# A change to a kernel

A Trainium2 kernel in raw Bass. Each change is traced through the code before it is run; then its result is given, and at the end why.

## The inputs

From the reference program:

~~~python
D_MODEL = 1024
BATCH = 1
SEQ = 256
DEPTH = 2
GRID_W = 64
CTX_LEN = 256
N_MIXERS = 2
EPS = 1e-6
N_MOD = 6
M_HEADS = 8
M_DK = 64
M_DV = 128
M_CHUNK = 64
M_CONV = 3
M_F_BIAS = 3.5
H_HEADS = 8
H_DK = 128
H_DV = 128
H_CHUNK = 32
FFN_HIDDEN = 2816
N_EXPERTS = 8
TOP_K = 2
EXPERT_HIDDEN = 2816
F32 = jnp.float32
kernel_name = 'hybrid_mlstm_hgrn2_moe_dit'
_drawn_inputs = setup_inputs
def setup_inputs(seed: int = 0) -> dict:
    key = jax.random.key(seed)
    keys = jax.random.split(key, 24)
    D = D_MODEL
    n_even = (DEPTH + 1) // 2
    n_odd = DEPTH // 2
    m_in = 2 * M_HEADS * M_DK + 2 * M_HEADS * M_DV + 4 * M_HEADS
    h_in = 3 * H_HEADS * H_DK + 2 * H_HEADS * H_DV
    def nrm(k, shape, scale):
        return jax.random.normal(k, shape, jnp.float32) * scale
    gate_offset = jnp.tile(jnp.array([0.0, M_F_BIAS, 0.0, M_F_BIAS], jnp.float32)[:, None], (1, M_HEADS))
    return {
        'x': nrm(keys[0], (BATCH, SEQ, D), 1.0),
        'c': nrm(keys[1], (BATCH, D), 1.0),
        'ctx': nrm(keys[2], (BATCH, CTX_LEN, D), 1.0),
        'c_ctx': nrm(keys[3], (D,), 1.0),
        'mod_w': nrm(keys[4], (DEPTH, D, N_MOD * D), 0.5 * D ** -0.5),
        'mod_b': nrm(keys[5], (DEPTH, N_MOD * D), 0.02),
        'norm_g': 1.0 + nrm(keys[6], (DEPTH, 4, D), 0.1),
        'm_w_in': nrm(keys[7], (n_even, D, m_in), D ** -0.5),
        'm_b_gate': gate_offset + nrm(keys[8], (n_even, 4, M_HEADS), 0.5),
        'm_w_conv': nrm(keys[9], (n_even, M_CONV, 2 * M_HEADS * M_DK), M_CONV ** -0.5),
        'm_g_head': 1.0 + nrm(keys[10], (n_even, M_HEADS * M_DV), 0.1),
        'm_w_out': nrm(keys[11], (n_even, M_HEADS * M_DV, D), (M_HEADS * M_DV) ** -0.5),
        'h_w_in': nrm(keys[12], (n_odd, D, h_in), D ** -0.5),
        'h_b_f': nrm(keys[13], (n_odd, 2, H_HEADS * H_DK), 0.1),
        'h_lb_raw': nrm(keys[14], (n_odd, 2, H_HEADS * H_DK), 1.0),
        'h_g_head': 1.0 + nrm(keys[15], (n_odd, H_HEADS * H_DV), 0.1),
        'h_w_out': nrm(keys[16], (n_odd, H_HEADS * H_DV, D), (H_HEADS * H_DV) ** -0.5),
        'f_w_gu': nrm(keys[17], (n_even, D, 2 * FFN_HIDDEN), D ** -0.5),
        'f_w_down': nrm(keys[18], (n_even, FFN_HIDDEN, D), FFN_HIDDEN ** -0.5),
        'e_w_router': nrm(keys[19], (n_odd, D, N_EXPERTS), D ** -0.5),
        'e_b_router': nrm(keys[20], (n_odd, N_EXPERTS), 0.01),
        'e_w_gu': nrm(keys[21], (n_odd, N_EXPERTS, D, 2 * EXPERT_HIDDEN), D ** -0.5),
        'e_w_down': nrm(keys[22], (n_odd, N_EXPERTS, EXPERT_HIDDEN, D), EXPERT_HIDDEN ** -0.5),
    }
def setup_inputs(seed=0):
    import zlib
    import numpy as np
    out = dict(_drawn_inputs(seed))
    spreads = {}
    factors = {'h_b_f': 2.876, 'e_b_router': 8.0}
    for name, (base, spread) in spreads.items():
        noise = np.random.default_rng([zlib.crc32(name.encode()), seed]).standard_normal(out[name].shape)
        drawn = base * np.exp(spread * noise) if base else spread * noise
        out[name] = jnp.asarray(drawn.astype(out[name].dtype))
    for name, factor in factors.items():
        out[name] = (out[name] * factor).astype(out[name].dtype)
    return out
~~~

## The kernel

This version passes the check below. Parts that the changes do not touch are left out, as marked.

~~~python
from contextlib import ExitStack
import concourse.bass as bass
from concourse import mybir
from concourse.alu_op_type import AluOpType as ALU
F32 = mybir.dt.float32
F32R = mybir.dt.float32r
I32 = mybir.dt.int32
U8 = mybir.dt.uint8
ACT = mybir.ActivationFunctionType
AX = mybir.AxisListType
P = 128
D = 1024
KD = D // P
CTX, LAT = 256, 256
T = CTX + LAT
NT = T // P
HALF = 512
EPS = 1e-6
N_MOD = 6
HEADS = 8
DV = 128
M_DK = 64
# ... lines 23 to 34 left out
RING = 2
SLOT = KD * HALF
# ... lines 37 to 41 left out
E_UP_UNITS = tuple((pair, side, sum(E_CHUNKS[pair][:u]), m)
# ... lines 43 to 55 left out
        self.engine, self.sem, self.n = engine, sem, 0
# ... lines 57 to 106 left out
    for first in range(0, FC, F_GROUP):
# ... lines 108 to 118 left out
    for first in (D, 0, 4 * D):
# ... lines 120 to 125 left out
class Background:
# ... lines 127 to 202 left out
    def take(self, dve, q, n, bank):
# ... lines 204 to 206 left out
        if self.is_gate(q):
# ... lines 208 to 210 left out
            self.nc.vector.tensor_tensor(gate, gate, k.ps[:, bank, :], ALU.mult).then_inc(self.taken, 1)
        else:
            j0, j1 = streams[0], streams[-1] + 1
            self.nc.vector.tensor_copy(k.mod_cols[:, m, :, j0:j1],
                                       k.ps[:, bank, 0:2 * KD].rearrange("p (c j) -> p c j", j=2)[:, :, j0:j1]).then_inc(self.taken, 1)
# ... lines 216 to 219 left out
class SideVector:
# ... lines 221 to 238 left out
    def multiply(self, act, n):
# ... lines 240 to 244 left out
        self.nc.scalar.activation(self.product, self.slots[c % 2], ACT.Copy, scale=self.k.c_cols[:, c, j:j + 1]).then_inc(self.scaled, 1)
# ... lines 246 to 261 left out
    def take(self, dve, bank):
        dve.wait_ge(self.summed, 1)
        self.nc.vector.tensor_copy(self.k.mod_cols[:, self.m, :, :],
                                   self.k.ps[:, bank, 0:2 * KD].rearrange("p (c j) -> p c j", j=2)).then_inc(self.taken, 1)
# ... lines 266 to 272 left out
def opening(k):
# ... lines 274 to 285 left out
    rows = k.ex[0:2, 2 * D:3 * D].rearrange("p (b n) -> p b n", b=2)
    staged = [x.rearrange("p (c n) -> p c n", c=KD) for x in k.first_units]
    with nc.Block() as block:
# ... lines 289 to 305 left out
        def _(pool):
# ... lines 307 to 314 left out
            pool.iota(iota_i[:, 0:384], pattern=[[1, 384]], base=0, channel_multiplier=0).then_inc(iota_made, 1)
            pool.iota(iota_i[:, 384:400], pattern=[[0, 2], [1, 8]], base=8, channel_multiplier=0).then_inc(iota_made, 1)
# ... lines 317 to 327 left out
        def _(act):
# ... lines 329 to 344 left out
            def copy_row(n):
# ... lines 346 to 348 left out
                nc.scalar.activation(rows[0:2, n % 2, :], k.ps[0:2, 2 + n % 2, :], ACT.Copy).then_inc(row_copied, 1)
# ... lines 350 to 416 left out
        def _(dve):
# ... lines 418 to 424 left out
            nc.vector.tensor_tensor(k.lb_exp[:, :], k.lb_raw[:, :], k.lb_raw[:, :], ALU.subtract).then_inc(lb_ready, 1)
# ... lines 426 to 473 left out
def norm_in(k, name, which, tiles, column_major=False, u_cols=None):
# ... lines 475 to 478 left out
    t0, t1 = tiles[0], tiles[-1] + 1
# ... lines 480 to 487 left out
    with nc.Block() as block:
# ... lines 489 to 503 left out
        def _(dve):
            dve.wait_ge(root, 1)
            nc.vector.reciprocal(k.rstd[:, t0:t1], k.rms[:, t0:t1]).then_inc(recip, 1)
# ... lines 507 to 524 left out
def residual_scalar(k, act, r, tiles, copies, summed=None):
    nc = k.nc
    if copies:
        for n, i in enumerate(tiles):
            act.wait_ge(r.ready, r.ready_value(i, 0))
            nc.scalar.activation(k.tok[:, i, 0:HALF], k.ps[:, r.bank(i, 0), :], ACT.Copy).then_inc(r.copied_a, 1)
# ... lines 531 to 540 left out
def residual_vector(k, dve, r, tiles, which, copies):
    nc = k.nc
    if copies:
        for n, i in enumerate(tiles):
            dve.wait_ge(r.ready, r.ready_value(i, 1))
            nc.vector.tensor_copy(k.tok[:, i, HALF:D], k.ps[:, r.bank(i, 1), :]).then_inc(r.copied_b, 1)
# ... lines 547 to 553 left out
def residual_sems(k, name, bank, ready_value):
    r = Names()
    r.bank, r.ready_value = bank, ready_value
# ... lines 557 to 559 left out
class TileTail:
    def __init__(self, k, name, gate, norm, banks, u, column_major, t0=0):
# ... lines 562 to 565 left out
        self.links, self.t0 = 0, t0
# ... lines 567 to 574 left out
    def squares_of_resid(self, act, i):
        k = self.k
        act.wait_ge(self.added, i - self.t0 + 1)
        self.nc.scalar.activation(k.tok[:, i, :], k.resid[:, i, :], ACT.Square, accum_out=k.ssq2[:, i:i + 1]).then_inc(self.squared2, 1)
        act.wait_ge(self.squared2, i - self.t0 + 1)
        self.nc.scalar.activation(k.rms2[:, i:i + 1], k.ssq2[:, i:i + 1], ACT.Sqrt, bias=k.eps[:, 0:1], scale=1.0 / D).then_inc(self.root2, 1)
    def normalize(self, act, i):
        k = self.k
        act.wait_ge(self.recip2, i - self.t0 + 1)
        self.nc.scalar.activation(k.tok[:, i, :], k.resid[:, i, :], ACT.Copy, scale=k.rstd2[:, i:i + 1]).then_inc(self.normed, 1)
    def into_resid(self, dve, i, parts):
        k, nc = self.k, self.nc
        dve.wait_ge(self.root, i - self.t0 + 1)
# ... lines 588 to 597 left out
    def reciprocal(self, dve, i):
        k = self.k
        dve.wait_ge(self.root2, i - self.t0 + 1)
        self.nc.vector.reciprocal(k.rstd2[:, i:i + 1], k.rms2[:, i:i + 1]).then_inc(self.recip2, 1)
    def turn(self, pe, i):
        k = self.k
        pe.wait_ge(self.normed, i - self.t0 + 1)
# ... lines 605 to 614 left out
    def shifted_by_scalar(self, act, j):
        k = self.k
        act.wait_ge(self.turned, 2 * j + 2 - self.t0)
# ... lines 618 to 621 left out
    def shifted_by_vector(self, dve, j):
        k = self.k
        dve.wait_ge(self.turned, 2 * j + 2 - self.t0)
# ... lines 625 to 628 left out
class Pieces:
    def __init__(self, k, name, u0, kinds, jobs, ready, high, low, u_raw=None, late=None, order=None, behind=None):
        self.nc, self.s, self.u0, self.kinds, self.jobs, self.ready = k.nc, k.stream, u0, kinds, jobs, ready
        self.high, self.low, self.u_raw = high, low, u_raw
# ... lines 633 to 648 left out
    def parts(self, p):
        high, low = self.late[p] if p in self.late else (self.high[p % 2], self.low[p % 2])
# ... lines 651 to 655 left out
    def split_high(self, act, p):
# ... lines 657 to 662 left out
        self.nc.scalar.activation(self.parts(p)[0], self.raw(p), ACT.Copy).then_inc(self.high_done, 1)
    def split_low(self, dve, p):
# ... lines 665 to 667 left out
        high, low = self.parts(p)
        self.nc.vector.tensor_tensor(low, self.raw(p), high.bitcast(F32), ALU.subtract).then_inc(self.low_done, 1)
    def split_u_high(self, act):
        for c in range(KD):
            self.nc.scalar.activation(self.k.u_high[:, c, :], self.u_raw[:, c, :], ACT.Copy).then_inc(self.u_high_done, 1)
            if c in (1, 3):
                self.split_high(act, c // 2)
    def split_u_low(self, dve):
        for c in range(KD):
            dve.wait_ge(self.u_high_done, c + 1)
            self.nc.vector.tensor_tensor(self.k.u_low[:, c, :], self.u_raw[:, c, :], self.k.u_high[:, c, :].bitcast(F32),
                                         ALU.subtract).then_inc(self.u_low_done, 1)
            if c in (1, 3):
                self.split_low(dve, c // 2)
def mlstm_in(k):
# ... lines 683 to 696 left out
    with nc.Block() as block:
# ... lines 698 to 717 left out
        def _(pe):
# ... lines 719 to 758 left out
            for r in range(24):
# ... lines 760 to 768 left out
                if r == 18:
                    for n, bank in enumerate((5, 6, 7, 0)):
                        bg.sum(pe, 0, n, bank, 0)
# ... lines 772 to 774 left out
                if r == 20:
                    pe.wait_ge(scan_ready, 1)
                    for q, src in enumerate((k.scan_a, k.scan_a_rev, k.scan_e, k.scan_e_rev)):
# ... lines 778 to 782 left out
        def _(act):
# ... lines 784 to 790 left out
            def copy(r):
                if r < 8:
                    act.wait_ge(conv_done, r + 1)
                    nc.scalar.activation(k.qk[:, r, :], pre[:, (r % 2) * HALF:(r % 2 + 1) * HALF], ACT.Silu).then_inc(job_copied, 1)
                elif r < 16:
                    i, half = r % 4, (r - 8) // 4
                    act.wait_ge(job_ready, r + 1)
                    nc.scalar.activation(k.vaug[:, i, 4 * half:4 * half + 4, 0:DV],
                                         k.ps[:, 1 + r % 4, :].rearrange("p (h d) -> p h d", h=4), ACT.Copy).then_inc(job_copied, 1)
# ... lines 800 to 830 left out
        def _(dve):
# ... lines 832 to 840 left out
            def scan_sums():
# ... lines 842 to 844 left out
                chain.link(nc.vector.scalar_tensor_tensor(out=t, in0=z, scalar=0.0, in1=t, op0=ALU.min, op1=ALU.subtract))
                chain.link(nc.vector.tensor_tensor_scan(z, t, k.zeros[0:16, :], 0.0, ALU.add, ALU.add))
                chain.link(nc.vector.scalar_tensor_tensor(out=i_sum, in0=k.ps[0:16, 6, :], scalar=k.gate_bias[0:16, 0:1],
                                                          in1=z, op0=ALU.add, op1=ALU.subtract))
# ... lines 849 to 879 left out
            for r in range(18, 24):
                w.split_low(dve, r + 2)
                if r == 18:
                    for n, bank in enumerate((5, 6, 7, 0)):
                        bg.take(dve, 0, n, bank)
# ... lines 885 to 891 left out
SEEN = {0: [(0, 4), (1, 4), (2, 4), (3, 4)], 1: [(0, 4), (0, 4), (2, 3), (2, 4)]}
SOURCES = {0: [[0], [0, 1], [0, 1, 2], [0, 1, 2, 3]], 1: [[0, 1], [1], [0, 1, 2, 3], [0, 1, 3]]}
def head_sums(k, first, end):
    return k.head_sum.rearrange("p (i h) -> p i h", h=HEADS)[:, :, first:end]
def scale_heads(k, engine, n, i, first, end):
    heads = k.tok[:, i, first * DV:end * DV].rearrange("p (h c) -> p h c", c=DV)
    scales = k.head_sum[:, n * HEADS + first:n * HEADS + end].unsqueeze(2).to_broadcast([P, end - first, DV])
# ... lines 899 to 903 left out
def mlstm_heads(k):
    nc = k.nc
    scored, spread, weighed, probs = k.sem("a_scored"), k.sem("a_spread"), k.sem("a_weighed"), k.sem("a_probs")
# ... lines 907 to 909 left out
    decay = k.ex[:, 0:4 * HALF].rearrange("p (s t) -> p s t", s=NT)
    part = k.ex[:, 4 * HALF:6 * HALF].rearrange("p (b t) -> p b t", b=2)
    turns = 2 * HEADS
    V_STEP, V_FIRST = 171, (5 * HALF, 6 * HALF + 345)
    flat_ps = k.ps.rearrange("p b n -> p (b n)")
    def value_of(d, i):
        at = V_FIRST[d] + i * V_STEP
        return flat_ps[:, at:at + DV + 1]
    def values_of(d, first, n):
        own = value_of(d, 0)
# ... lines 920 to 925 stand in the diff
        def _(sp):
# ... lines 927 to 936 stand in the diff
                for j in range(NT):
                    bank, col = score_cols(j)
                    t0 = 0 if j < 2 else 256
                    last = nc.tensor.matmul(k.ps[:, bank, col + t0:col + T], k.qk[base:base + 64, 4 + h // 2, j * P:(j + 1) * P],
                                            k.qk[base:base + 64, h // 2, t0:T], start=True, stop=True)
                last.then_inc(scored, 1)
            def spread_m(n):
                h, d = n // 2, n % 2
                if n >= 2:
# ... lines 946 to 951 left out
            def values(n):
# ... lines 953 to 956 left out
                for i in (0, 1, 2, 3) if d == 0 else (1, 2, 3, 0):
# ... lines 958 to 960 left out
                    for m, j in enumerate(js):
# ... lines 962 to 974 left out
                    values(n - 1)
            values(turns - 1)
        @block.scalar
        def _(act):
            def squares_of(h):
                act.wait_ge(added, h + 1)
                if h >= 2:
                    act.wait_ge(squares, NT * (h - 1))
                for i in range(NT):
# ... lines 984 to 989 stand in the diff
                nc.scalar.activation(k.m_high[0:16, d, :], src[0:16, :], ACT.Copy).then_inc(m_split, 1)
            for n in range(turns):
                h, d = n // 2, n % 2
                if n >= 5 and n % 2:
                    squares_of((n - 5) // 2)
                act.wait_ge(spread, n + 1)
                for j in range(NT):
                    t0, t1 = (x * P for x in SEEN[d][j])
                    if n:
# ... lines 999 to 1004 stand in the diff
            nc.scalar.activation(sums, sums, ACT.Sqrt, bias=k.eps[:, 0:1], scale=1.0 / DV).then_inc(rooted, 1)
        @block.vector
        def _(dve):
            chain = Chain(dve, own)
            for d, src in enumerate((k.scan_m, k.scan_m_rev)):
                dve.wait_ge(m_split, 2 * d + 2)
                nc.vector.tensor_tensor(k.m_low[0:16, d, :], src[0:16, :], k.m_high[0:16, d, :].bitcast(F32), ALU.subtract).then_inc(m_split, 1)
            def weigh(n):
                h, d = n // 2, n % 2
                dve.wait_ge(scored, h + 1)
                if n >= 2:
                    dve.wait_ge(turn_done, n - 1)
                for j in range(NT):
                    t0, t1 = (x * P for x in SEEN[d][j])
                    bank, col = score_cols(j)
                    dve.wait_ge(weighed, 4 * n + j + 1)
                    nc.vector.scalar_tensor_tensor(out=prob[:, n % 2, j, t0:t1], in0=k.ps[:, bank, col + t0:col + t1],
                                                   scalar=SHIFT, in1=decay[:, j, t0:t1], op0=ALU.mult,
                                                   op1=ALU.mult).then_inc(probs, 1)
            def finish(n):
                h, d = n // 2, n % 2
                dve.wait_ge(turn_done, n + 1)
                out_den, out_values = values_of(d, DV, 1).rearrange("p i c -> p (i c)"), values_of(d, 0, DV)
                den = k.den[:, n % 2, :]
                chain.link(nc.vector.tensor_tensor(den, out_den, k.e_cols[:, :, 8 * d + h], ALU.max))
                chain.link(nc.vector.scalar_tensor_tensor(out=den, in0=out_den, scalar=-1.0, in1=den,
                                                          op0=ALU.mult, op1=ALU.max))
                chain.link(nc.vector.reciprocal(den, den))
                if n >= 2:
# ... lines 1034 to 1043 stand in the diff
            chain.link(nc.vector.reciprocal(sums, sums))
            scale_all(k, nc.vector, 0, 4)
        @block.gpsimd
        def _(pool):
            def add(h):
                pool.wait_ge(summed, 2 * h + 2)
                hv = k.tok[:, :, h * DV:(h + 1) * DV]
                pool.tensor_tensor(hv, part[:, 0, :].rearrange("p (i c) -> p i c", i=NT),
                                   part[:, 1, :].rearrange("p (i c) -> p i c", i=NT), ALU.add).then_inc(added, 1)
            pool.memset(k.zero_rows, 0.0).then_inc(zeros_made, 1)
            for n in range(turns):
                d = n % 2
                pool.wait_ge(probs, 4 * n + 4)
                flat = k.u_area[:, d * NT * T:(d + 1) * NT * T]
                diag = bass.AP(flat.tensor, flat.offset, [list(flat.ap[0]), [T + P, NT], [1, P]])
                sign = 1 if d == 0 else -1
                pool.affine_select(out=diag, in_=diag, compare_op=ALU.is_ge, fill=0.0, base=0,
# ... lines 1061 to 1063 left out
            add(HEADS - 1)
def mixer_out(k, name, unit, tiles, gain0, gate_of, column_major, heads_scaled, u_next, vector=None):
    nc, s, u0 = k.nc, k.stream, k.plan[unit]
    n_t = len(tiles)
    t0 = tiles[0]
# ... lines 1069 to 1071 left out
    tail = TileTail(k, name + "_tail", 0, 1, k.ps.rearrange("p (b j t) n -> p j b t n", b=2, j=2), u_next, False, t0)
    late = {4 + q: tuple(k.late_rows[:, n * W_PIECE:(n + 1) * W_PIECE] for n in (2 * q, 2 * q + 1)) for q in range(2)}
    bg, scaled = k.bg, k.sem(name + "_scaled")
    w = Pieces(k, name, u0, ["rows"] * 2, [range(n_t), range(n_t, 2 * n_t)], first_half, k.out_parts[:2], k.out_parts[2:], late=late,
               order={4: 2, 5: 3, 6: 0, 7: 1}, behind={6: 2, 7: 3})
    width = n_t * P
    col0 = t0 * P
    sums_of = lambda n: k.head_sum[:, n * HEADS + 4:(n + 1) * HEADS]
    split_behind = (0, 2, 5, 7)
    h_cols = k.big[:, 0:KD * T].rearrange("p (c t) -> p c t", c=KD)
    with nc.Block() as block:
# ... lines 1083 to 1096 left out
        def _(act):
            if heads_scaled:
                h = HEADS - 1
                for i in tiles:
                    nc.scalar.activation(k.junk[:, i * DV:(i + 1) * DV], k.tok[:, i, h * DV:(h + 1) * DV], ACT.Square,
                                         accum_out=k.head_sum[:, i * HEADS + h:i * HEADS + h + 1]).then_inc(squared, 1)
                act.wait_ge(squared, n_t)
                sums = head_sums(k, h, HEADS)
                nc.scalar.activation(sums, sums, ACT.Sqrt, bias=k.eps[:, 0:1], scale=1.0 / DV).then_inc(rooted, 1)
            else:
                for n, i in enumerate(tiles):
# ... lines 1108 to 1111 left out
            for h in range(HEADS):
                act.wait_ge(cols_copied, h + 1)
                nc.scalar.activation(k.u_high[:, h, col0:col0 + width], h_cols[:, h, col0:col0 + width], ACT.Copy).then_inc(w.u_high_done, 1)
# ... lines 1115 to 1118 left out
            for n, i in enumerate(tiles):
# ... lines 1120 to 1124 left out
            rest = k.ssq_b[:, t0:t0 + n_t]
            nc.scalar.activation(rest, rest, ACT.Identity, bias=k.eps[:, 0:1], scale=1.0 / D).then_inc(rest_ready, 1)
            act.wait_ge(rest_ready, 1)
            def squares_of_y(i):
                n = i - t0
# ... lines 1130 to 1135 left out
            squares_of_y(t0)
# ... lines 1137 to 1148 left out
        def _(dve):
            def low(h):
                dve.wait_ge(w.u_high_done, h + 1)
                cols = slice(col0, col0 + width)
                nc.vector.tensor_tensor(k.u_low[:, h, cols], h_cols[:, h, cols], k.u_high[:, h, cols].bitcast(F32),
                                        ALU.subtract).then_inc(w.u_low_done, 1)
            def last_head():
                dve.wait_ge(rooted, 1)
                sums = head_sums(k, HEADS - 1, HEADS)
                nc.vector.reciprocal(sums, sums).then_inc(own, 1)
                dve.wait_ge(own, 1)
                heads = k.tok[:, :, (HEADS - 1) * DV:HEADS * DV]
                nc.vector.tensor_tensor(heads, heads, sums.to_broadcast([P, NT, DV]), ALU.mult).then_inc(normed, 1)
            if not heads_scaled:
                for n in range(n_t):
                    dve.wait_ge(squared, n + 1)
                    nc.vector.tensor_reduce(out=sums_of(n), in_=k.sq[:, n, 0:HALF].rearrange("p (h c) -> p h c", h=HEADS // 2),
                                            op=ALU.add, axis=AX.X).then_inc(own, 1)
            def later_heads():
                for n, i in enumerate(tiles):
# ... lines 1169 to 1171 left out
                    scale_heads(k, nc.vector, n, i, HEADS // 2, HEADS).then_inc(normed, 1)
            for h in range(HEADS):
# ... lines 1174 to 1181 left out
                if h:
                    low(h - 1)
# ... lines 1184 to 1189 left out
                elif heads_scaled and h == 2:
                    scale_all(k, nc.vector, 4, HEADS - 1).then_inc(normed, 1)
                if vector and h in (3, 5):
                    bg.item(dve, vector * KD + h // 2 - 1)
            low(HEADS - 1)
# ... lines 1195 to 1216 left out
        def _(pe):
# ... lines 1218 to 1228 left out
            def products(p, i):
                half, q = p // 4, w.quarter(p)
                wh, wl = w.parts(p)
                for m in range(2):
                    c, first, final = 2 * q + m, p % 4 == 0 and m == 0, p % 4 == 3 and m == 1
                    pe.wait_ge(w.u_low_done, HEADS if half else c + 1)
# ... lines 1235 to 1263 left out
def feed_forward(k):
# ... lines 1265 to 1311 left out
    with nc.Block() as block:
# ... lines 1313 to 1326 left out
        def _(pe):
            pe.nop().then_inc(used, W_BUFS)
            def group(g, c):
                for p in range(2 * c):
                    q, side = p // 2, p % 2
                    bank = 2 * (q % 3) + side
                    if q < 3:
                        pe.wait_ge(y_added, g * 8 + (bank + 1))
# ... lines 1335 to 1401 left out
        def _(act):
            def split(g, c, p):
# ... lines 1404 to 1407 left out
                nc.scalar.activation(piece(k.fw_high, g, c, p), raw(c, p), ACT.Copy).then_inc(high_done, 1)
            def post(g, c, p):
# ... lines 1410 to 1414 left out
                elif 0 < p <= 2 * c and p % 2 == 0:
                    q -= 1
                    act.wait_ge(mult_done, g * F_GROUP + (2 + q + 1))
                    nc.scalar.activation(k.fh_high[:, q, :], hid_raw[:, q % 2, :], ACT.Copy).then_inc(hid_high, 1)
            for m in range(KD):
                nc.scalar.activation(k.u_high[:, m, :], k.u_raw[:, m, :], ACT.Copy).then_inc(u_high, 1)
# ... lines 1421 to 1445 left out
        def _(dve):
            dve.nop().then_inc(y_added, 8)
            dve.nop().then_inc(mult_done, 2)
            def split(g, c, p):
                dve.wait_ge(high_done, g * per + (p + 1))
                nc.vector.tensor_tensor(piece(k.fw_low, g, c, p), raw(c, p), piece(k.fw_high, g, c, p).bitcast(F32), ALU.subtract).then_inc(low_done, 1)
            def post(g, c, p):
# ... lines 1453 to 1457 left out
                elif 0 < p <= 2 * c and p % 2 == 0:
                    q -= 1
                    dve.wait_ge(hid_high, g * F_GROUP + (q + 1))
                    nc.vector.tensor_tensor(k.fh_low[:, q, :], hid_raw[:, q % 2, :], k.fh_high[:, q, :].bitcast(F32),
                                            ALU.subtract).then_inc(hid_low, 1)
# ... lines 1463 to 1483 left out
            for m in range(KD):
                dve.wait_ge(u_high, m + 1)
                nc.vector.tensor_tensor(k.u_low[:, m, :], k.u_raw[:, m, :], k.u_high[:, m, :].bitcast(F32), ALU.subtract).then_inc(u_low, 1)
# ... lines 1487 to 1505 left out
def hgrn_in(k):
# ... lines 1507 to 1532 left out
    with nc.Block() as block:
# ... lines 1534 to 1546 left out
        def _(pe):
            for p in range(4 * units):
# ... lines 1549 to 1558 left out
                for n in (jobs_of[u] if w.by_rows(p) else jobs_after(p)):
                    _, kind, i = jobs[n]
                    rows = kind in ("f_row", "v")
# ... lines 1562 to 1586 left out
        def _(act):
            def take(n):
                u, kind, i = jobs[n]
# ... lines 1590 to 1595 left out
                elif kind == "f_col":
                    c = (u % 2) * 4 + i
                    col = (u // 2) * KD + c
                    nc.scalar.activation(k.f_cols[:, u // 2, c, :], k.ps[:, n % BANKS, 0:LAT], ACT.Sigmoid,
                                         bias=k.vcol[:, 104 + col:105 + col]).then_inc(copied_a, 1)
# ... lines 1601 to 1615 left out
        def _(pool):
            pool.memset(bg.bias_rows[7], 0.0).then_inc(bg.cleared, 1)
            pool.wait_ge(lb_in, 32)
            pool.tensor_tensor(lb, lb, lb, ALU.subtract).then_inc(lb_row, 1)
        @block.vector
        def _(dve):
            chain = Chain(dve, own)
            def take(n):
                u, kind, i = jobs[n]
# ... lines 1625 to 1633 left out
                elif kind == "f_col":
                    dve.wait_ge(*freed(n))
                    c = (u % 2) * 4 + i
                    col = (u // 2) * KD + c
# ... lines 1638 to 1672 left out
def hgrn_pairs(k):
# ... lines 1674 to 1698 left out
    with nc.Block() as block:
        @block.tensor
        def _(pe):
# ... lines 1702 to 1725 left out
            for level in range(-1, LEVELS + 1):
                for g in range(2):
# ... lines 1728 to 1743 left out
                    for i in range(2):
                        bank = bank_of(n, i)
# ... lines 1746 to 1771 left out
        def _(dve):
# ... lines 1773 to 1776 left out
            def take(level, g):
                n = (level + 1) * 2 + g
                for i in range(2):
                    bank = bank_of(n, i)
# ... lines 1781 to 1829 left out
        def _(act):
# ... lines 1831 to 1834 left out
            def keep_state(m):
                act.wait_ge(stated, m + 1)
                nc.scalar.activation(k.state[:, 4 * m:4 * m + 4, :], k.ps[:, 6 + m % 2, :].rearrange("p (h c) -> p h c", h=4),
                                     ACT.Copy).then_inc(copied, 1)
# ... lines 1839 to 1871 left out
            for g in range(2):
                n = (LEVELS + 1) * 2 + g
                for i in range(2):
                    act.wait_ge(paired, 2 * n + i + 1)
                    nc.scalar.activation(k.pair_cross[:, g, i, :, :], k.ps[:, bank_of(n, i), :].rearrange("p (h t) -> p h t", h=G),
                                         ACT.Copy).then_inc(cross_taken, 1)
# ... lines 1878 to 1942 left out
def routing(k):
# ... lines 1944 to 1947 left out
    L, EQ, CAND, OH1, OH2, L2, _, SEL = (r[:, n, :, :] for n in range(8))
    V1, V2, IDX, W1, W2, EX = (r[:, 8 + n // 4, :, 2 * (n % 4):2 * (n % 4) + 1] for n in range(6))
    per = lambda v: v.to_broadcast([P, 2, EXPERTS])
    with nc.Block() as block:
# ... lines 1952 to 1966 left out
        def _(act):
            for i in range(2):
                nc.scalar.activation(k.tok_high[:, i, :], k.tok[:, 2 + i, :], ACT.Copy).then_inc(parts, 1)
            act.wait_ge(k.e_loaded[0], 16)
            for p in range(2):
                nc.scalar.activation(piece(k.w_high, p), raw_piece(k, p), ACT.Copy).then_inc(k.e_high_done, 1)
# ... lines 1973 to 1975 left out
            nc.scalar.activation(piece(k.w_high, 2), raw_piece(k, 2), ACT.Copy).then_inc(k.e_high_done, 1)
        @block.vector
        def _(dve):
# ... lines 1979 to 1983 left out
            nc.vector.tensor_tensor(piece(k.w_low, 0), raw_piece(k, 0), piece(k.w_high, 0).bitcast(F32),
                                    ALU.subtract).then_inc(k.e_low_done, 1)
# ... lines 1986 to 1998 left out
            nc.vector.tensor_tensor(EX, V2, V1, ALU.subtract).then_inc(diff, 1)
# ... lines 2000 to 2019 left out
    (_, m), n, b = chunks_of(p % (2 * E_UNITS)), width_of(p % (2 * E_UNITS)), p % E_BUFS
# ... lines 2021 to 2023 left out
    (_, m), n, b, j = chunks_of(p), width_of(p), p % 2, p // 2
    slot = k.e_ring[:, (j % E_RING) * E_SLOT:(j % E_RING + 1) * E_SLOT]
    return slot[:, 0:2 * m * n].rearrange("p (c n) -> p c n", c=m)[:, :, b * n:(b + 1) * n]
def load_expert_unit(k, sp, e, j):
    slot = k.e_ring[:, (j % E_RING) * E_SLOT:(j % E_RING + 1) * E_SLOT]
    if j < len(E_UP_UNITS):
        pair, side, c, m = E_UP_UNITS[j]
        first, n = E_COLS[2 * pair][0], 2 * E_COLS[2 * pair][1]
# ... lines 2032 to 2036 left out
def experts(k):
# ... lines 2038 to 2062 left out
    def tile_of(p):
        if p >= Y0:
            return None
        pair, side, c, m = E_UP_UNITS[p // 2]
        return (2 * pair + p % 2, side) if c + m == KD else None
    def rows_of_tile(t):
        first, n = E_COLS[t]
# ... lines 2070 to 2076 left out
    with nc.Block() as block:
# ... lines 2078 to 2167 left out
        def _(pe):
# ... lines 2169 to 2217 left out
            def one_expert(it, final):
# ... lines 2219 to 2230 left out
                for p in range(Y0):
                    pair, side, c, m = E_UP_UNITS[p // 2]
                    b = p % 2
                    if c == 0:
                        pe.wait_ge(S.hid_done if side else S.silu_ready, it * TILES + 2 * pair + b + 1)
# ... lines 2236 to 2255 left out
        def _(act):
            def split(it, p):
# ... lines 2258 to 2261 left out
                nc.scalar.activation(piece(k.w_high, p), raw_piece(k, p), ACT.Copy).then_inc(S.high_done, 1)
            def first_list_rows():
                act.wait_ge(S.gathered, 1)
                for half in range(2):
                    nc.scalar.activation(k.list_rows[:, half * HALF:(half + 1) * HALF], k.ps[:, 4 + half, :], ACT.Copy).then_inc(S.rows_copied, 1)
# ... lines 2267 to 2272 left out
            def list_high(m):
                act.wait_ge(S.list_made, m + 1)
                act.wait_ge(S.list_made_a, m + 1)
                nc.scalar.activation(k.list_h, k.list_raw, ACT.Copy).then_inc(S.list_high, 1)
# ... lines 2277 to 2281 left out
            def keep_y(it, half):
# ... lines 2283 to 2285 left out
                nc.scalar.activation(k.y_rows[:, half * HALF:(half + 1) * HALF], k.ps[:, 4 + half, :], ACT.Copy).then_inc(S.y_kept, 1)
# ... lines 2287 to 2290 left out
            def y_high(it, half):
                act.wait_ge(S.used, it * PIECES + (E_BUFS + PIECES - 1 + half))
                nc.scalar.activation(k.ey_high[:, half * HALF:(half + 1) * HALF], k.ps[:, 4 + half, :], ACT.Copy).then_inc(S.y_high, 1)
            def one_expert(it, final):
                for p in range(PIECES):
# ... lines 2296 to 2301 left out
                    if p - 1 in HIDDEN_TURNS:
# ... lines 2303 to 2305 left out
                        nc.scalar.activation(k.hid_h[:, first:first + m, :],
                                             k.ps[:, 7 - t % 2, 0:m * P].rearrange("p (f t) -> p f t", f=m), ACT.Copy).then_inc(S.hid_high, 1)
                    if p == 9 and final:
                        act.wait_ge(S.pturned, 1)
                        nc.scalar.activation(k.place_cols[:, :], k.ps[:, 6, 0:256], ACT.Copy).then_inc(S.pcopied, 1)
# ... lines 2311 to 2335 left out
        def _(dve):
# ... lines 2337 to 2339 left out
            def split(it, p):
                dve.wait_ge(S.high_done, it * PIECES + (p + 1))
                nc.vector.tensor_tensor(piece(k.w_low, p), raw_piece(k, p), piece(k.w_high, p).bitcast(F32), ALU.subtract).then_inc(S.low_done, 1)
# ... lines 2343 to 2352 left out
            def list_low(m):
                dve.wait_ge(S.list_high, m + 1)
                nc.vector.tensor_tensor(k.list_l, k.list_raw, k.list_h.bitcast(F32), ALU.subtract).then_inc(S.list_low, 1)
# ... lines 2356 to 2372 left out
            def one_expert(it, final):
                for p in range(PIECES):
# ... lines 2375 to 2382 left out
                    if p - 1 in HIDDEN_TURNS:
# ... lines 2384 to 2386 left out
                        nc.vector.tensor_tensor(k.hid_l[:, first:first + m, :],
                                                k.ps[:, 7 - t % 2, 0:m * P].rearrange("p (f t) -> p f t", f=m),
                                                k.hid_h[:, first:first + m, :].bitcast(F32), ALU.subtract).then_inc(S.hid_low, 1)
# ... lines 2390 to 2402 left out
            def y_low(half):
                dve.wait_ge(S.y_high, half + 1)
                cols = slice(half * HALF, (half + 1) * HALF)
                nc.vector.tensor_tensor(k.ey_low[:, cols], k.ps[:, 4 + half, :], k.ey_high[:, cols].bitcast(F32), ALU.subtract).then_inc(S.y_low, 1)
# ... lines 2407 to 2420 left out
            for i in range(2):
# ... lines 2422 to 2424 left out
                for half in range(2):
                    cols = slice(half * HALF, (half + 1) * HALF)
# ... lines 2427 to 2429 left out
def hybrid_mlstm_hgrn2_moe(nc, a, out, stages=99):
    with ExitStack() as stack:
        def sb(name, shape, dtype=F32):
            return stack.enter_context(nc.sbuf_tensor(name, shape, dtype))
        stage_sems = []
        def sem(name):
            stage_sems.append(nc.alloc_semaphore(name))
            return stage_sems[-1]
        k = Names()
        k.nc, k.a, k.out, k.sem = nc, a, out, sem
        resid_at = -(-nc.sbuf_base // 32) * 32
# ... lines 2441 to 2446 left out
        k.ones, k.ident, k.before, k.after = (sb(n, [P, P]) for n in ("ones", "ident", "before", "after"))
# ... lines 2448 to 2467 left out
        k.head_sum = sb("head_sum", [P, NT * HEADS])
        base = -(-nc.sbuf_base // 64) * 64
        def at(name, words, first, dtype=F32):
            return nc.alloc_sbuf_tensor_at(name, [P, words], dtype, offset=base + 4 * first)[:, :]
        chunked = lambda area: area.rearrange("p (c t) -> p c t", c=KD)
        k.u_area = at("u_area", KD * T, 0)
        k.u_cols = k.u_area.rearrange("p (c t) -> p c t", c=KD)
        k.u_high, k.u_low = chunked(at("u_high", KD * T, 0, F32R)), chunked(at("u_low", KD * T, KD * T, F32R))
        k.ring = at("ring", RING * SLOT, 2 * KD * T)
        bg_at = 2 * KD * T + RING * SLOT
        bg_area = at("bg_area", 4 * D, bg_at)
        k.bg_ring = bg_area[:, 0:2 * D]
        big_words = 2 * KD * T + NT * HEADS * VST
        big_at = bg_at + 4 * D
        k.big = at("big", big_words, big_at)
        k.u_raw = chunked(k.big[:, KD * T:2 * KD * T])
        parts = W_BUFS * W_PIECE
        k.fh_high, k.fh_low = (at(n, F_GROUP * T, big_at + m * F_GROUP * T, F32R).rearrange("p (f t) -> p f t", f=F_GROUP)
                               for m, n in enumerate(("fh_high", "fh_low")))
        k.fd_high, k.fd_low = (at(n, 4 * D, m * 4 * D, F32R).rearrange("p (f n) -> p f n", f=4) for m, n in enumerate(("fd_high", "fd_low")))
        k.u_turned = chunked(k.ex)
        k.fw_high = at("fw_high", parts, big_at + 2 * F_GROUP * T, F32R)
        k.fw_low = at("fw_low", parts, big_at + 2 * F_GROUP * T + parts, F32R)
        k.qk = k.big[:, 0:KD * T].rearrange("p (c t) -> p c t", c=KD)
        k.o_cols = k.big[:, KD * T:2 * KD * T].rearrange("p (c t) -> p c t", c=KD)
        k.vaug = k.big[:, 2 * KD * T:big_words].rearrange("p (i h c) -> p i h c", i=NT, h=HEADS)
        k.sq = k.big[:, 2 * KD * T:2 * KD * T + NT * D].rearrange("p (i n) -> p i n", i=NT)
        k.late_rows = at("late_rows", 4 * D, big_at + 2 * KD * T, F32R)
# ... lines 2496 to 2503 left out
        k.joined = at("joined", KD * LAT, KD * T).rearrange("p (c t) -> p c t", c=KD)
# ... lines 2505 to 2507 left out
        k.m_high, k.m_low = (at(n, 2 * T, KD * T + m * 2 * T, F32R).rearrange("p (d t) -> p d t", d=2) for m, n in enumerate(("m_high", "m_low")))
        k.m_pick = at("m_pick", 16, KD * T + 4 * T, F32R)
        k.zero_rows = at("zero_rows", D, KD * T + 4 * T + 64)
        k.lists = nc.dram_tensor("expert_rows", [LIST_BLOCKS, P, D], F32, kind="Internal").ap()
# ... lines 2512 to 2525 left out
        k.ps = stack.enter_context(nc.psum_tensor("ps", [P, 8, HALF], F32))
        k.x_in = stack.enter_context(nc.semaphore("x_in"))
        k.stream = WeightStream(k.ring, [stack.enter_context(nc.semaphore(f"loaded{i}")) for i in range(RING)])
        plan_stream(k)
        k.q_fac = k.stream.slot(k.plan["h_out"] + 1).rearrange("p (d c t) -> p d c t", d=2, c=KD)
        k.first_units = [k.u_area, at("first_unit1", KD * T, KD * T), bg_area, k.big[:, 0:KD * T]]
        k.bg = Background(k, lambda name: stack.enter_context(nc.semaphore(name)))
        near, far = ({j: bg_area[:, (2 + j) * D:(3 + j) * D] for j in range(2)}, {j: k.ex[:, (2 + j) * D:(3 + j) * D] for j in range(2)})
        k.bg.acc = {q: far if q in (3, 5) else {1: near[0]} if q >= 6 else near for q in range(9)}
        k.bias_zero = k.gate[:, 1, 0, :]
        k.bg.bias_rows = {q: k.bias_zero if q < 2 else k.junk if q < 7 else near[1] for q in range(9)}
        words = 4 * NT * D
        resid_first, tok_first, ex_first, junk_first = ((resid_at - base + n * words) // 4 for n in (0, 1, 3, 4))
        spare = big_at + big_words
        m_parts = [at(f"m_part{n}", W_PIECE, first, F32R) for n, first in
                   enumerate((tok_first + HALF, tok_first + HALF + D, tok_first + HALF + 2 * D, spare))]
        h_parts = [at(f"h_part{n}", W_PIECE, first, F32R) for n, first in
# ... lines 2543 to 2548 stand in the diff
            k.tok_high = at("tok_high", 2 * D, first_word + 2 * NT * D, F32R).rearrange("p (i n) -> p i n", i=2)
            k.tok_low = at("tok_low", 2 * D, first_word + NT * D, F32R).rearrange("p (i n) -> p i n", i=2)
        def place_ring():
            assert E_RING * E_SLOT == RING * SLOT + 4 * D
            k.e_ring = at("e_ring", E_RING * E_SLOT, 2 * KD * T)
            k.e_loaded = [sem(f"e_loaded{i}") for i in range(E_RING)]
        def place_experts():
            for first, end, group in ((0, 2 * KD * T, (("w_high3", E_PIECE, F32R), ("e_hid", 2 * HALF, F32), ("hid_h", FC * P, F32R),
                                                       ("list_h", KD * P, F32R), ("list_l", KD * P, F32R))),
# ... lines 2558 to 2563 left out
                                      (ex_first, ex_first + HALF, (("places", 2 * P, F32R), ("place_cols", 2 * P, F32R)))):
                for name, words, dtype in group:
                    area[name] = at(name, words, first, dtype)
                    first += words
# ... lines 2568 to 2588 left out
        for n, stage in enumerate(order[:stages]):
# ... lines 2590 to 2598 left out
def kernel(**inputs):
# ... lines 2600 to 2604 left out
    for name in _INS:
        array = _np.ascontiguousarray(inputs[name])
        arrays[f"in_{name}_dram"] = array
        args[name] = nc.dram_tensor(f"in_{name}_dram", array.shape, mybir.dt.from_np(array.dtype), kind="ExternalInput").ap()
    out = nc.dram_tensor("out_0_dram", inputs["x"].shape, F32, kind="ExternalOutput").ap()
# ... lines 2610 to 2612 left out
~~~

## The check

Each version is built for the chip and then run in the instruction-level simulator with its race detector on. The run must end, and the outputs must be finite and agree with the reference within bounds. A version can fail by a data race, a semaphore race, a deadlock, NaN or inf, wrong values, a read of memory that it has not written, or a refusal by the build. The simulator fills memory that was never written with NaN and refuses most reads of bytes that still belong to an earlier tile.

## Change 1, to the kernel above

~~~diff
--- before.py
+++ after.py
@@ -920,6 +920,12 @@
         return bass.AP(own.tensor, own.offset + first, [list(own.ap[0]), [V_STEP, NT], [1, n]])
     def score_cols(j):
         return (j, 0) if j < 2 else (2, (j - 2) * 256 - 256)
+    split_q, split_k, low_q, low_k = k.sem("a_split_q"), k.sem("a_split_k"), k.sem("a_low_q"), k.sem("a_low_k")
+    twice_in = [k.sem(f"a_twice_in{n}") for n in range(2)]
+    PAIRS = HEADS // 2
+    own_rows, other_rows = (slice(0, M_DK), slice(M_DK, P)), (slice(M_DK, P), slice(0, M_DK))
+    stacks = lambda pair, kind, odd: k.stacks[(pair - 1) % 2][kind][odd]
+    words = lambda pair, kind, odd: stacks(pair, kind, odd).bitcast(F32)
     zeros_made, lists_zeroed = k.sem("a_zeros_made"), k.sem("a_lists_zeroed")
     with nc.Block() as block:
         @block.sync
@@ -927,10 +933,38 @@
             sp.wait_ge(zeros_made, 1)
             sp.dma_start(k.lists.rearrange("b p n -> p b n"),
                          k.zero_rows.unsqueeze(1).to_broadcast([P, LIST_BLOCKS, D])).then_inc(lists_zeroed, 16)
+            for pair in range(1, PAIRS):
+                sp.wait_ge(split_q, 2 * pair)
+                for odd in range(2):
+                    stack = words(pair, "q_high", odd)
+                    sp.dma_start(stack[other_rows[odd], :], stack[own_rows[odd], :]).then_inc(twice_in[pair % 2], 16)
+                sp.wait_ge(low_q, 2 * pair)
+                for odd in range(2):
+                    stack = words(pair, "q_low", odd)
+                    sp.dma_start(stack[other_rows[odd], :], stack[own_rows[odd], :]).then_inc(twice_in[pair % 2], 16)
+                sp.wait_ge(low_k, 2 * pair)
+                for odd in range(2):
+                    sp.dma_start(words(pair, "k", odd)[other_rows[odd], :], k.k_low.bitcast(F32)[own_rows[odd], :]).then_inc(twice_in[pair % 2], 16)
             sp.wait_ge(lists_zeroed, 16)
         @block.tensor
         def _(pe):
+            def stacked_scores(h):
+                pe.wait_ge(probs, 8 * h)
+                pair, odd = h // 2, h % 2
+                if not odd:
+                    pe.wait_ge(twice_in[pair % 2], 96 * ((pair + 1) // 2))
+                keys = stacks(pair, "k", odd)
+                for j in range(NT):
+                    bank, col = score_cols(j)
+                    t0 = 0 if j < 2 else 256
+                    out = k.ps[:, bank, col + t0:col + T]
+                    for m, kind in enumerate(("q_high", "q_low")):
+                        last = nc.tensor.matmul(out, keys[:, j * P:(j + 1) * P], stacks(pair, kind, odd)[:, t0:T],
+                                                start=(m == 0), stop=(m == 1))
+                last.then_inc(scored, 1)
             def scores(h):
+                if h >= 2:
+                    return stacked_scores(h)
                 if h:
                     pe.wait_ge(probs, 8 * h)
                 base = (h % 2) * 64
@@ -984,6 +1018,17 @@
                     at = ((h % 2) * NT + i) * DV
                     nc.scalar.activation(k.junk[:, at:at + DV], k.tok[:, i, h * DV:(h + 1) * DV], ACT.Square,
                                          accum_out=k.head_sum[:, i * HEADS + h:i * HEADS + h + 1]).then_inc(squares, 1)
+            def high(pair, what):
+                if pair == 3 and what == "q":
+                    act.wait_ge(scored, 4)
+                if pair >= 2 and what == "k":
+                    act.wait_ge(twice_in[(pair - 1) % 2], 96 * (pair // 2))
+                for odd in range(2):
+                    rows = own_rows[odd]
+                    if what == "q":
+                        nc.scalar.activation(stacks(pair, "q_high", odd)[rows, :], k.qk[rows, pair, :], ACT.Copy).then_inc(split_q, 1)
+                    else:
+                        nc.scalar.activation(stacks(pair, "k", odd)[rows, :], k.qk[rows, 4 + pair, :], ACT.Copy).then_inc(split_k, 1)
             nc.scalar.activation(k.m_pick[0:16, :], k.ident[0:16, 0:16], ACT.Copy).then_inc(m_split, 1)
             for d, src in enumerate((k.scan_m, k.scan_m_rev)):
                 act.wait_ge(m_split, 2 * d + 1)
@@ -999,6 +1044,8 @@
                         act.wait_ge(probs, 4 * (n - 1) + j + 1)
                     nc.scalar.activation(decay[:, j, t0:t1], k.ps[:, 3 + d, t0:t1], ACT.Exp, scale=-1.0,
                                          bias=k.a_cols[:, j, 8 * d + h:8 * d + h + 1]).then_inc(weighed, 1)
+                if n // 4 + 1 < PAIRS and n % 4 < 2:
+                    high(n // 4 + 1, "qk"[n % 4])
             squares_of(HEADS - 2)
             act.wait_ge(squares, NT * (HEADS - 1))
             sums = head_sums(k, 0, HEADS - 1)
@@ -1034,10 +1081,23 @@
                     dve.wait_ge(added, n // 2)
                 nc.vector.tensor_tensor(part[:, d, :].rearrange("p (i c) -> p i c", i=NT), out_values,
                                         den.unsqueeze(2).to_broadcast([P, NT, DV]), ALU.mult).then_inc(summed, 1)
+            def low(pair, what):
+                for odd in range(2):
+                    rows = own_rows[odd]
+                    if what == "q":
+                        dve.wait_ge(split_q, 2 * (pair - 1) + odd + 1)
+                        nc.vector.tensor_tensor(stacks(pair, "q_low", odd)[rows, :], k.qk[rows, pair, :],
+                                                words(pair, "q_high", odd)[rows, :], ALU.subtract).then_inc(low_q, 1)
+                    else:
+                        dve.wait_ge(split_k, 2 * (pair - 1) + odd + 1)
+                        nc.vector.tensor_tensor(k.k_low[rows, :], k.qk[rows, 4 + pair, :],
+                                                words(pair, "k", odd)[rows, :], ALU.subtract).then_inc(low_k, 1)
             for n in range(turns):
                 weigh(n)
                 if n:
                     finish(n - 1)
+                if n // 4 + 1 < PAIRS and n % 4 in (1, 2):
+                    low(n // 4 + 1, "qk"[n % 4 - 1])
             finish(turns - 1)
             dve.wait_ge(rooted, 1)
             sums = head_sums(k, 0, HEADS - 1)
@@ -2543,6 +2603,12 @@
                    enumerate((resid_first, resid_first + D, junk_first, spare))]
         k.out_parts = [at(f"out_part{n}", W_PIECE, (resid_at - base + 3 * words) // 4 + n * W_PIECE, F32R) for n in range(4)]
         k.m_parts_high, k.m_parts_low, k.h_high, k.h_low = m_parts[:2], m_parts[2:], h_parts[:2], h_parts[2:]
+        gate_spare, ex_spare, low_spare = (resid_at - base + 2 * words) // 4 + 3 * D, ex_first + 3 * D, KD * T + 4 * T + 64 + D
+        stack_at = ({"q_high": (bg_at, bg_at + HALF), "q_low": (bg_at + D, bg_at + D + HALF), "k": (bg_at + 2 * D, bg_at + 2 * D + HALF)},
+                    {"q_high": (gate_spare, gate_spare + HALF), "q_low": (ex_spare, ex_spare + HALF), "k": (bg_at + 3 * D + HALF, low_spare)})
+        k.stacks = [{kind: [at(f"stack{n}_{kind}{odd}", HALF, first, F32R) for odd, first in enumerate(firsts)]
+                     for kind, firsts in stack_at[n].items()} for n in range(2)]
+        k.k_low = at("k_low", HALF, bg_at + 3 * D, F32R)
         area = {}
         def place_tokens():
             first_word = (resid_at - base) // 4
~~~

### Trace

1. Hunks in order.
- H1: new semaphores `split_q`, `split_k`, `low_q`, `low_k`, `twice_in[0..1]`; `stacks` picks set `(pair-1)%2`; `words` views a stack as F32.
- H2 (SP): six SBUF-to-SBUF DMAs per pair 1..3, partitions 0-63 to 64-127 or back, on `twice_in[pair%2]`.
- H3 (PE): `stacked_scores` for h≥2, two F32R matmuls per j into banks 0-2.
- H4, H5 (ACT): `high` writes `q_high` and `k` stacks after the Exp of turns 0,1,4,5,8,9.
- H6 (DVE): `low` writes `q_low` and `k_low` after turns 1,2,5,6,9,10.
- H7: places the stacks and `k_low` in `bg_area`, the gate area, `ex` and behind `zero_rows`.

2. Placement, in words. Set 0: `bg_at`+0..3072. `k_low`: +3072..3584. Set 1 `k[0]`: +3584..4096, the end of `bg_area` (4·D). Set 1 `q_low`: `ex`+3072..4096; `decay` takes 0..2048 and `part` 2048..3072, so the three are disjoint. `low_spare` = 4096+2048+64+1024 = 7232, the end of `zero_rows` (6208..7232), and runs to 7744, below `ring` at 8192. Set 1 `q_high` takes words 3072..4096 of the third area. The declaration of `k.gate` is left out, so which slice this is cannot be read. `bg.acc` uses `near` = `bg_area`+2048..4096, and `mlstm_in` calls `bg.take(dve, 0, ...)` at r=18. Whether an accumulator stays live across this stage is in lines left out. No printed overlap among the new buffers.

3. Is every byte that PE reads written? For `q_high` and `q_low`, the own rows come from ACT or DVE and the other rows from the DMA. For `k`, the own rows hold the high part from ACT and the other rows hold `k_low[own_rows[odd]]`, which DVE writes for both values of `odd`. All 128×512 are covered. Contracting [kh; kl] with [qh; qh] and then [ql; ql] gives (kh+kl)·(qh+ql), the full product. For `odd`=1 the halves swap on both operands alike.

4. PSUM flags. Bank 2 holds j=2 at columns 0..256 (col −256, t0 256) and j=3 at 256..512. The j=2 group ends before the `start` of j=3 clears the bits. The Trainium skill, "PSUM — Partial Sum Buffer", states that this clears bits and not data. N is 512 or 256. The PE wait `probs ≥ 8h` covers DVE's reads of the previous head.

5. Operand legality. The Trainium skill, "DMA: Bandwidth & Descriptors", says a float32r destination always casts, and a cast needs GpSimd. Every new SP DMA uses `words(...)` or `k.k_low.bitcast(F32)`, so both sides are F32 and no cast arises. In `low`, both inputs use the same `rows` and start in one quadrant. The matmul operands are F32R tensors partly filled by an F32 DMA from bytes that an engine already rounded. On whether the build accepts such a producer, the Trainium skill does not say; no verdict can rest on it.

6. Counts. `split_q`, `split_k`, `low_q`, `low_k` each gain 2 per pair. SP waits for 2·pair = 2, 4, 6; DVE waits 1,2 / 3,4 / 5,6. `twice_in[1]` gets 96 from pair 1 and reaches 192 with pair 3; `twice_in[0]` gets 96 from pair 2. PE waits `96*((pair+1)//2)` = 96, 96, 192. ACT waits `twice_in[1] ≥ 96` for pair 2 and `twice_in[0] ≥ 96` for pair 3. All are full totals, of six DMAs (96) or of twelve (192).

7. Can pair 3's DMAs help meet a wait for 96 on `twice_in[1]`? They follow `split_q ≥ 6`, from `high(3,"q")` after turn 8. ACT passed its own wait on 96 in `high(2,"k")` after turn 5. `high(3,"q")` waits `scored ≥ 4`, and the third increment of `scored` comes behind PE's wait on 96 in `stacked_scores(2)`. Both waiters are past before the count moves on.

8. Reuse of set 0 by pair 3. PE reads it in scores(2) and scores(3). `act.wait_ge(scored, 4)` precedes the `q_high` write and, on the same queue, the later `k` write. The increment sits on the last matmul, and matmuls complete in order. DVE's `q_low` write waits `split_q ≥ 5`; SP's writes wait `split_q ≥ 6`. Pair 1's DMA reads and writes ended at 96, before scores(2). DVE's pair 1 reads of `q_high` and `k` precede `low_q ≥ 2` and `low_k ≥ 2`, which precede those DMAs. The chain holds.

9. Reuse of `k_low`. `low(2,"k")` waits `split_k ≥ 3`, and `high(2,"k")` waits for pair 1's 96, which includes the DMAs reading `k_low`. `low(3,"k")` waits `split_k ≥ 5`, behind `twice_in[0] ≥ 96`. The earlier DVE write of the same bytes is also ordered through `low_k` and the DMA. DMA and engine touch one stack only on disjoint partitions: while DVE reads `q_high[rows]`, the DMA writes `other_rows`.

10. Progress, pair 1. ACT: `high(1,"q")` after turn 0, `high(1,"k")` after turn 1, no waits. DVE at n=1: `weigh(1)`, `finish(0)`, `low q`; at n=2: `weigh(2)` needs `scored ≥ 2`, `finish(1)` needs `turn_done ≥ 2`, then `low k`. PE's `stacked_scores(2)` waits `probs ≥ 16`, that is `weigh(3)`, which DVE issues after `low k`. The old code already had this `probs` wait, so whatever `weigh(3)` needs from PE stood before scores(2). `finish(1)` needs `values(1)`; `weigh(3)` already waits `turn_done ≥ 2`, the same count. The PE loop order is partly left out, yet these waits show it cannot block.

11. Progress, pairs 2 and 3. `high(2,"k")` after turn 5 waits on pair 1's DMAs, which depend only on turns ≤ 2. `low(2,"k")` at n=6 precedes `weigh(7)`, which scores(4) needs (`probs ≥ 32`); `finish(5)` needs `turn_done ≥ 6`, as `weigh(7)` does. `high(3,"q")` after turn 8: the Exps of turn 8 wait `probs ≥ 29..32`, from `weigh(7)`, which needed `scored ≥ 4`, so the wait is already met. `high(3,"k")` needs pair 2's DMAs, issued after n=6. `low(3,"k")` at n=10 precedes `weigh(11)` for scores(6). SP first waits `zeros_made`, from the memset at the head of Pool's queue. No cycle forms.

12. End of the block. SP waits only `lists_zeroed`, but PE waits for 96 and 192, the final totals, so every new DMA has landed before scores(6).

13. Weighing. No printed line yields a race, a cycle, an unwritten read or a wrong product. The riskiest new access is ACT's rewrite of set 0 for pair 3 against PE's reads, closed by `act.wait_ge(scored, 4)`. The open points are the liveness of `bg_area` and the gate slice (step 2) and the F32 DMA into F32R matmul operands (step 5), neither decided by printed lines. The forecast is a pass.

Verdict before the run: it passes the check (chance of passing: 66 in 100).

### Result

The version passed the check. It also gave the right result on a Trainium2 chip.

## Why change 1 passed

A near version read memory that it had not written, or went out of bounds:

~~~text
RuntimeError: Attempt to read data for sbuf tensor stack_words0_q_high0_92 (id: 87) accessed memory that's potentially conflicting with
  - stack0_q_high0_80 (line 2531, 
~~~

From that version to this one:

~~~diff
--- before.py
+++ after.py
@@ -926,5 +926,5 @@
     own_rows, other_rows = (slice(0, M_DK), slice(M_DK, P)), (slice(M_DK, P), slice(0, M_DK))
     stacks = lambda pair, kind, odd: k.stacks[(pair - 1) % 2][kind][odd]
-    words = lambda pair, kind, odd: k.stack_words[(pair - 1) % 2][kind][odd]
+    words = lambda pair, kind, odd: stacks(pair, kind, odd).bitcast(F32)
     zeros_made, lists_zeroed = k.sem("a_zeros_made"), k.sem("a_lists_zeroed")
     with nc.Block() as block:
@@ -945,5 +945,5 @@
                 sp.wait_ge(low_k, 2 * pair)
                 for odd in range(2):
-                    sp.dma_start(words(pair, "k", odd)[other_rows[odd], :], k.k_low_words[own_rows[odd], :]).then_inc(twice_in[pair % 2], 16)
+                    sp.dma_start(words(pair, "k", odd)[other_rows[odd], :], k.k_low.bitcast(F32)[own_rows[odd], :]).then_inc(twice_in[pair % 2], 16)
             sp.wait_ge(lists_zeroed, 16)
         @block.tensor
@@ -2607,8 +2607,7 @@
         stack_at = ({"q_high": (bg_at, bg_at + HALF), "q_low": (bg_at + D, bg_at + D + HALF), "k": (bg_at + 2 * D, bg_at + 2 * D + HALF)},
                     {"q_high": (gate_spare, gate_spare + HALF), "q_low": (ex_spare, ex_spare + HALF), "k": (bg_at + 3 * D + HALF, low_spare)})
-        k.stacks, k.stack_words = ([{kind: [at(f"{name}{n}_{kind}{odd}", HALF, first, dtype) for odd, first in enumerate(firsts)]
-                                     for kind, firsts in stack_at[n].items()} for n in range(2)]
-                                   for name, dtype in (("stack", F32R), ("stack_words", F32)))
-        k.k_low, k.k_low_words = at("k_low", HALF, bg_at + 3 * D, F32R), at("k_low_words", HALF, bg_at + 3 * D)
+        k.stacks = [{kind: [at(f"stack{n}_{kind}{odd}", HALF, first, F32R) for odd, first in enumerate(firsts)]
+                     for kind, firsts in stack_at[n].items()} for n in range(2)]
+        k.k_low = at("k_low", HALF, bg_at + 3 * D, F32R)
         area = {}
         def place_tokens():
~~~

The weakest point was the F32 view of the F32R stacks. ACT writes the own rows through `stacks(pair, "q_high", odd)`; the SP DMA and DVE's `low` read them through `words(...)`. The view is needed because the Trainium skill, "DMA: Bandwidth & Descriptors", says a float32r destination always casts, and only GpSimd casts.

In the near version `words` returned `k.stack_words`, a second tensor from `at(...)` at the same offset. ACT wrote `stack0_q_high0`; the read went through `stack_words0_q_high0`, whose own rows nothing had written under that name. The message names exactly this pair. It does not name the reader, likely the pair-1 `q_high` DMA behind `split_q ≥ 2` or the subtract in `low(1, "q")`. The deciding rule is the simulator's, from the message: most reads of bytes that belong to another tensor, this one among them, are refused, even when a semaphore orders them.

`words = lambda pair, kind, odd: stacks(pair, kind, odd).bitcast(F32)` keeps writer and reader on one tensor, and `k.k_low.bitcast(F32)` does the same in place of `k_low_words`. Both versions address the same bytes behind the same waits, so the near version was likely harmless on the chip (not run). The reuse of set 0 by pair 3 is held by `act.wait_ge(scored, 4)`, and the reuse of `k_low` by the `twice_in` waits of 96.

The trace in hindsight. Steps 3, 5 and 8 decided it: full coverage, F32 views, ordered reuse. Step 5 noted the bitcast only against casting, never that it keeps reads on the written tensor.

Step 11 holds: "the Exps of turn 8 wait `probs ≥ 29..32`, from `weigh(7)`, which needed `scored ≥ 4`, so the wait is already met" stands, since 4·7+j+1 = 29..32 and h+1 = 4. Step 9 is false as worded in "DMA and engine touch one stack only on disjoint partitions": the `q_high` DMA reads the own rows that DVE's `low` also reads, which is harmless because both only read. Step 8's "which precede those DMAs" fits only the `q_low` and `k` DMAs, since the `q_high` DMAs wait only for `split_q`; the count of 96 still covers all six.

The pass and the chip result settle both open doubts: these F32 DMAs between SBUF tensors into F32R matmul operands build and compute correctly here, and `bg_area` and the gate slice held nothing live. Step 2 (`k.gate`, `bg.acc`) and step 10 (PE loop order) rested on left-out lines.

To carry over. When a change reads an SBUF buffer under a second dtype, check that the view is a `.bitcast` of the tensor that was written and not a second allocation at the same offset, since the simulator refuses most reads of bytes written under another tensor's name.
